# A change to a kernel

A Trainium2 kernel in raw Bass. Each change is traced through the code before it is run; then its result is given, and at the end why.

## The inputs

From the reference program:

~~~python
D_MODEL = 1024
BATCH = 1
SEQ = 512
DEPTH = 1
DEC_BATCH = 8
DEC_SEQ = 4
PAST_LEN = 2048
PAGE_SIZE = 128
HEAD_DIM = 64
ATTN_WIDTH = D_MODEL // 2
N_HEADS = ATTN_WIDTH // HEAD_DIM
CONV_WIDTH = D_MODEL - ATTN_WIDTH
CONV_K = 3
MIX_WIDTH = ATTN_WIDTH + CONV_WIDTH
IN_COLS = 3 * ATTN_WIDTH + 3 * CONV_WIDTH
BRANCHES = ((128, 1), (512, 4), (2048, 16))
W_MAX = 2048
Q_BLOCK = 128
ROPE_THETA = 10000.0
N_EXPERTS = 64
TOP_K = 8
N_GROUPS = 8
TOPK_GROUPS = 4
D_EXPERT = D_MODEL // 4
D_SHARED = D_EXPERT
ROUTED_SCALE = 2.5
MOE_BLOCK = 128
EPS = 1e-6
kernel_name = 'hymba_dilated_conv_moe_step'
_drawn_inputs = setup_inputs
def setup_inputs(seed: int = 0) -> dict:
    key = jax.random.key(seed)
    ks = jax.random.split(key, 24)
    def nrm(k, shape, scale):
        return jax.random.normal(k, shape, jnp.float32) * scale
    d = D_MODEL
    buf = min(W_MAX, PAST_LEN)
    return {
        'x_prompt': nrm(ks[0], (BATCH, SEQ, d), 1.0),
        'x_sample': nrm(ks[1], (DEC_BATCH, DEC_SEQ, d), 1.0),
        'c_prompt': nrm(ks[2], (BATCH, d), 1.0),
        'c_sample': nrm(ks[3], (DEC_BATCH, d), 1.0),
        'cache_k': nrm(ks[4], (DEPTH, DEC_BATCH, buf, N_HEADS, HEAD_DIM), 1.0),
        'cache_v': nrm(ks[5], (DEPTH, DEC_BATCH, buf, N_HEADS, HEAD_DIM), 1.0),
        'state_conv': nrm(ks[6], (DEPTH, DEC_BATCH, CONV_K - 1, CONV_WIDTH), 1.0),
        'w_ada': nrm(ks[7], (DEPTH, d, 6 * d), 0.5 * d ** -0.5),
        'b_ada': nrm(ks[8], (DEPTH, 6 * d), 0.02),
        'w_in': nrm(ks[9], (DEPTH, d, IN_COLS), d ** -0.5),
        'conv_w': nrm(ks[10], (DEPTH, CONV_K, CONV_WIDTH), CONV_K ** -0.5),
        'g_attn_out': 1.0 + nrm(ks[11], (DEPTH, ATTN_WIDTH), 0.02),
        'g_conv_out': 1.0 + nrm(ks[12], (DEPTH, CONV_WIDTH), 0.02),
        'w_out': nrm(ks[13], (DEPTH, MIX_WIDTH, d), MIX_WIDTH ** -0.5),
        'w_router': nrm(ks[14], (DEPTH, d, N_EXPERTS), d ** -0.5),
        'router_bias': nrm(ks[15], (DEPTH, N_EXPERTS), 0.01),
        'w_exp_gate': nrm(ks[16], (DEPTH, N_EXPERTS, d, D_EXPERT), d ** -0.5),
        'w_exp_up': nrm(ks[17], (DEPTH, N_EXPERTS, d, D_EXPERT), d ** -0.5),
        'w_exp_down': nrm(ks[18], (DEPTH, N_EXPERTS, D_EXPERT, d), D_EXPERT ** -0.5),
        'w_sh_gate': nrm(ks[19], (DEPTH, d, D_SHARED), d ** -0.5),
        'w_sh_up': nrm(ks[20], (DEPTH, d, D_SHARED), d ** -0.5),
        'w_sh_down': nrm(ks[21], (DEPTH, D_SHARED, d), D_SHARED ** -0.5),
        'g_final': 1.0 + nrm(ks[22], (d,), 0.02),
    }
def setup_inputs(seed=0):
    import zlib
    import numpy as np
    out = dict(_drawn_inputs(seed))
    spreads = {}
    factors = {'g_attn_out': 3.823, 'g_conv_out': 4.006, 'g_final': 2.812}
    for name, (base, spread) in spreads.items():
        noise = np.random.default_rng([zlib.crc32(name.encode()), seed]).standard_normal(out[name].shape)
        drawn = base * np.exp(spread * noise) if base else spread * noise
        out[name] = jnp.asarray(drawn.astype(out[name].dtype))
    for name, factor in factors.items():
        out[name] = (out[name] * factor).astype(out[name].dtype)
    return out
~~~

## The kernel

This version passes the check below. Parts that the changes do not touch are left out, as marked.

~~~python
import numpy as np
from contextlib import ExitStack
import concourse.bass as bass
from concourse import mybir
F32 = mybir.dt.float32
BF16 = mybir.dt.bfloat16
I32 = mybir.dt.int32
U32 = mybir.dt.uint32
ALU = mybir.AluOpType
ACT = mybir.ActivationFunctionType
AX = mybir.AxisListType
P = 128
D = 1024
KC = D // P
SEQ, DEC_B, DEC_T = 512, 8, 4
NS = DEC_B * DEC_T
NTOK = SEQ + NS
NPT = SEQ // P
NT = NPT + 1
HEADS, HD = 8, 64
W = HEADS * HD
WC = W // P
PAST, WIN = 2048, 512
WIN0 = PAST - WIN
SPARSE = WIN0 // 16
SK = WIN + 4 * SPARSE + NS
NE, TOPK, NGRP, GSZ = 64, 8, 8, 8
# ... lines 28 to 30 left out
LANE = 64
# ... lines 32 to 44 left out
A_SN = 512
A_BD = A_SN + 2 * SK
A_SEL = A_BD + W
A_END = A_SEL + 2 * NS
def rows(t):
# ... lines 50 to 55 left out
def constants():
# ... lines 57 to 95 left out
    half = HD // 2
# ... lines 97 to 105 left out
def layer(nc, io):
    ctx = ExitStack()
    def sem(name):
        return ctx.enter_context(nc.semaphore(name))
    def keep(name, shape, dt=F32):
        return ctx.enter_context(nc.sbuf_tensor("sb_" + name, shape, dt))
    psum = ctx.enter_context(nc.psum_tensor("psum", [P, 8, 512], F32))
    mod_rows = nc.dram_tensor("mod_rows", (1 + DEC_B, 6 * D), F32, kind="Internal").ap()
    h_rows = nc.dram_tensor("h_rows", (NTOK, D), F32, kind="Internal").ap()
    expert_rows = nc.dram_tensor("expert_rows", (NTOK * TOPK, D), F32, kind="Internal").ap()
    cst = keep("cst", [P, C_END])
    stream = keep("stream", [P, 96 * 256])
# ... lines 118 to 124 left out
    stored = sem("stored")
    n_stores = [0]
    def store(eng, dst, src):
        n_stores[0] += 1
        return eng.dma_start(dst, src).then_inc(stored, 16)
    def store_rows(eng, name, src):
        store(eng, io[name + "_prompt"].rearrange("a b (t p) h d -> p (a b t) (h d)", p=P), src[:, 0:NPT, :])
        store(eng, io[name + "_sample"].rearrange("a b t h d -> (a b t) (h d)"), src[0:NS, NPT, :])
    def bc_row(ap_row, n):
        return ap_row.broadcast_to([n, ap_row.shape[1]])
# ... lines 135 to 140 stand in the diff
            return st.enter_context(nc.sbuf_tensor("sb_" + name, shape, dt))
        k_sb, v_sb = keeps["k"], keeps["v"]
        q_sb = attn
        xh = tmp("xh", [P, NT, D])
        hT = tmp("hT", [P, KC, NTOK])
        up = tmp("up", [P, WC, 2 + SEQ])
        us = tmp("us", [P, WC, DEC_B, 2 + DEC_T])
        rope = tmp("rope", [P, 2, NT, HD])
# ... lines 149 to 163 left out
        slots = stream[:, :].rearrange("p (s n) -> p s n", s=6)
        slab = slots[:, 0:3, :].rearrange("p s (k n) -> p s k n", k=2)
        ring = slots[:, 3:6, :].rearrange("p s (k n) -> p s k n", k=KC)
# ... lines 167 to 171 left out
        slab_in = [sem(f"s1_slab{i}") for i in range(3)]
        w_in = [sem(f"s1_w{i}") for i in range(3)]
        slab_used = sem("s1_slab_used")
        cst_in, c_in, bias_in, x_in, small_in = (sem(f"s1_{n}") for n in
                                                 ("cst_in", "c_in", "bias_in", "x_in", "small_in"))
        c_exp, turned, cT_ok = (sem(f"s1_{n}") for n in ("c_exp", "turned", "cT_ok"))
        TURN_C, TURN_STATE, TURN_MOD, TURN_TAIL = 1, 2, 3, 4
        mod_ok, mod_out, mt_ok = (sem(f"s1_{n}") for n in ("mod_ok", "mod_out", "mt_ok"))
        h_ok, hT_ps, hT_a, hT_v = (sem(f"s1_{n}") for n in ("h_ok", "hT_ps", "hT_a", "hT_v"))
        part_ps, part_ok, merged, merge_read = (sem(f"s1_{n}") for n in
                                                ("part_ps", "part_ok", "merged", "merge_read"))
        proj, qk_ok, v_ok = (sem(f"s1_{n}") for n in ("proj", "qk_ok", "v_ok"))
        cmm, hc_ok, gcb_ok = (sem(f"s1_{n}") for n in ("cmm", "hc_ok", "gcb_ok"))
        st_ok, pads = (sem(f"s1_{n}") for n in ("st_ok", "pads"))
        sq_ok, ssq_ps, tail_ok, tail_sb = (sem(f"s1_{n}") for n in
                                           ("sq_ok", "ssq_ps", "tail_ok", "tail_sb"))
        ms_ok, cms_ok, rs_ok = (sem(f"s1_{n}") for n in ("ms_ok", "cms_ok", "rs_ok"))
        v_step = sem("s1_v_step")
        order = [3, 5, 4, 0, 1, 2]
        ada_bank = (1, 2, 7)
        with nc.Block() as block:
            @block.sync
            def _(sp):
                def load_slab(n):
                    if n >= 3:
                        sp.wait_ge(slab_used, n - 2)
                    s, u = n // 4, n % 4
                    src = io["w_ada"][0][2 * u * P:2 * (u + 1) * P, s * 4 * W:(s + 1) * 4 * W]
                    sp.dma_start(slab[:, n % 3], src.rearrange("(k p) n -> p k n", p=P)).then_inc(slab_in[n % 3], 16)
                def load_block(j):
                    if j >= 3:
                        sp.wait_ge(cmm, WC * (j - 2))
                    src = io["w_in"][0][:, order[j] * W:(order[j] + 1) * W]
                    sp.dma_start(ring[:, j % 3], src.rearrange("(k p) n -> p k n", p=P)).then_inc(w_in[j % 3], 16)
                sp.dma_start(c_sb[0:1, :], io["c_prompt"]).then_inc(c_in, 16)
                sp.dma_start(c_sb[1:, :], io["c_sample"]).then_inc(c_in, 16)
                sp.dma_start(cst[:, :], io["cst"]).then_inc(cst_in, 16)
                sp.dma_start(xh[:, 0:NPT, :], io["x_prompt"][0].rearrange("(t p) n -> p t n", p=P)).then_inc(x_in, 16)
                sp.dma_start(xh[0:NS, NPT, :], io["x_sample"].rearrange("b t n -> (b t) n")).then_inc(x_in, 16)
# ... lines 211 to 213 left out
                    load_block(j)
                for n in range(4, 8):
                    load_slab(n)
                load_block(3)
                for n in range(8, 11):
                    load_slab(n)
# ... lines 220 to 225 stand in the diff
                sp.wait_ge(qk_ok, 2 * NPT)
                sp.wait_ge(merge_read, 5)
                store_rows(sp, "k", k_sb)
            @block.gpsimd
            def _(pool):
                pool.memset(mod[:, :, :], 0.0).then_inc(pads, 1)
# ... lines 232 to 234 left out
                pool.dma_start(rope[:, :, :, :], io["rope"].rearrange("p (a t n) -> p a t n", a=2, t=NT)).then_inc(small_in, 16)
                pool.dma_start(state[:, :], io["state_conv"].rearrange("a b t n -> (a b t) n")).then_inc(small_in, 16)
                for j in range(3):
                    pool.dma_start(convw[:, j, :], io["conv_w"][0, j].rearrange("(c p) -> p c", p=P),
                                   allow_slow_non_contiguous=True).then_inc(small_in, 16)
                for j, g in enumerate(("g_attn_out", "g_conv_out")):
                    pool.dma_start(gains[:, j, :], io[g][0].rearrange("(c p) -> p c", p=P),
                                   allow_slow_non_contiguous=True).then_inc(small_in, 16)
                pool.wait_ge(cst_in, 16)
                for ready, dst, src in ((ms_ok, ss[:, 0], ss[:, 1]), (cms_ok, conv_r, cs)):
                    pool.wait_ge(ready, 1)
                    for r, a, b in ((P, 0, NPT), (NS, NPT, NT)):
                        pool.tensor_tensor(dst[0:r, a:b], src[0:r, a:b], cst[0:r, C_POW:C_POW + 1].broadcast_to([r, b - a]), ALU.pow).then_inc(rs_ok, 1)
                pool.wait_ge(rs_ok, 4)
            @block.scalar
            def _(act):
                act.wait_ge(pads, 1)
                bias = io["b_ada"].rearrange("a (s j n) -> a s j n", s=3, j=4)
                for j in range(4):
                    act.dma_start(mod[32 * j:32 * j + 1 + DEC_B, :, :],
                                  bias[:, :, j, :].broadcast_to([1 + DEC_B, 3, W])).then_inc(bias_in, 16)
                act.wait_ge(turned, TURN_C)
                act.activation(c_tmp[0], psum[:, 0, 0:KC * 9], ACT.Exp, scale=-1.0).then_inc(c_exp, 1)
                def normalize(t):
                    r = rows(t)
                    act.activation(xh[0:r, t, :], xh[0:r, t, :], ACT.Copy, scale=ss[0:r, 0, t:t + 1]).then_inc(h_ok, 1)
                def take_hT(t):
                    act.wait_ge(hT_ps, 2 * t + 1)
                    act.copy(hT[:, 0:4, t * P:t * P + rows(t)],
                             psum[:, 3 + (2 * t) % 4, :].rearrange("p (k n) -> p k n", k=4)[:, :, 0:rows(t)]).then_inc(hT_a, 1)
# ... lines 265 to 274 left out
                for k in range(1, KC, 2):
                    act.activation(hT[:, k, 0:SEQ], hT[:, k, 0:SEQ], ACT.Identity, bias=modT[:, 0, k, 0:1],
                                   scale=modT[:, 1, k, 0:1]).then_inc(hT_a, 1)
                def take_part(j):
# ... lines 279 to 281 left out
                    act.copy(part[:, :], psum[:, 5, :]).then_inc(part_ok, 1)
                def take_hc(m):
                    act.wait_ge(cmm, m + 1)
                    act.copy(hcT[:, m, 0:SEQ], psum[:, 3 + m % 2, :]).then_inc(hc_ok, 1)
# ... lines 286 to 294 left out
                act.copy(hcT[:, :, SEQ:], psum[:, 6, 0:WC * NS].rearrange("p (c n) -> p c n", c=WC)).then_inc(merge_read, 1)
# ... lines 296 to 302 left out
                for m in range(WC):
                    act.wait_ge(gcb_ok, WC + m + 1)
                    act.activation(hcT[:, m, :], convT[:, m, :], ACT.Square).then_inc(sq_ok, 1)
                    act.activation(convg[:, m, :], convT[:, m, :], ACT.Copy, scale=gains[:, 1, m:m + 1]).then_inc(sq_ok, 1)
# ... lines 307 to 310 left out
                def take_v(t):
                    act.wait_ge(proj, 2 * NPT + t + 1)
                    act.copy(v_sb[:, t, :], psum[:, (2 * NPT + t) % 3, :]).then_inc(v_ok, 1)
# ... lines 314 to 317 left out
                act.copy(v_sb[0:NS, NPT, :], psum[0:NS, 6, :]).then_inc(v_ok, 1)
# ... lines 319 to 322 left out
            def _(v):
                n_step = [0]
                def step(ins):
                    n_step[0] += 1
                    ins.then_inc(v_step, 1)
                def settle():
                    v.wait_ge(v_step, n_step[0])
# ... lines 330 to 349 left out
                for t in range(NT):
                    v.wait_ge(hT_ps, 2 * t + 2)
                    v.tensor_copy(hT[:, 4:8, t * P:t * P + rows(t)],
                                  psum[:, 3 + (2 * t + 1) % 4, :].rearrange("p (k n) -> p k n", k=4)[:, :, 0:rows(t)]).then_inc(hT_v, 1)
                def add_bias(s):
                    v.wait_ge(slab_used, 4 * s + 4)
# ... lines 356 to 375 left out
                scale, shift = (modT[:, a, :, 1:].unsqueeze(3).broadcast_to([P, KC, DEC_B, DEC_T]) for a in (1, 0))
# ... lines 377 to 444 left out
                for j, dst in ((0, q_sb), (1, k_sb)):
# ... lines 446 to 453 left out
                    for t in range(NPT):
                        n = j * NPT + t
                        v.wait_ge(proj, n + 1)
# ... lines 457 to 463 left out
            def _(pe):
# ... lines 465 to 470 left out
                def modulation(slabs):
                    for n in slabs:
# ... lines 473 to 478 left out
                        last.then_inc(slab_used, 1)
# ... lines 480 to 522 left out
                for t in range(NT):
                    r = rows(t)
                    pe.wait_ge(h_ok, t + 1)
                    for half in range(2):
                        i = 2 * t + half
                        if i >= 4:
                            pe.wait_ge((hT_a, hT_v)[half], t - 1)
# ... lines 530 to 553 left out
                for j in range(3):
# ... lines 555 to 569 left out
                    for t in range(NPT):
# ... lines 571 to 579 left out
                        last.then_inc(proj, 1)
# ... lines 581 to 585 left out
    wout_conv_in, wout_attn_in, shared_in = sem("wout_conv_in"), sem("wout_attn_in"), sem("shared_in")
# ... lines 587 to 594 left out
    def load_down(eng, dst, down, signal):
        eng.dma_start(dst[:, KC * 2 * FE:], down.rearrange("(p k) n -> p (k n)", p=P)).then_inc(signal, 16)
    def stage_2():
# ... lines 598 to 603 left out
        masks = tmp("masks", [P, A_END])
        qT = tmp("qT", [P, WC, SEQ])
        kT = tmp("kT", [P, WC, SEQ])
# ... lines 607 to 609 left out
        pT = tmp("pT", [P, 2, NPT, SEQ])
        nmax = tmp("nmax", [P, 2, NPT * WC])
        den = tmp("den", [P, WC, NPT, 2])
        rden = tmp("rden", [P, NPT, 2, HD])
        mixed = tmp("mixed", [P, SEQ])
        square = tmp("square", [P, SEQ])
        spare = pT[:, :, :, :].rearrange("p h t n -> p (h t n)")
        sp0 = tmp("s_probs", [P, SK])
        spT_of = [spare[:, 9 * P * g:9 * P * (g + 1)].rearrange("p (t n) -> p t n", t=9) for g in range(2)]
        sp_of = (sp0[:, :], spare[:, 18 * P:18 * P + SK])
        s_out = spare[0:NS, 18 * P + SK:18 * P + SK + W]
# ... lines 621 to 633 stand in the diff
        pT_ps, pT_a, pT_v, pv, rden_ok, rden_ps = (sem(f"s2_{n}") for n in ("pT_ps", "pT_a", "pT_v", "pv", "rden_ok", "rden_ps"))
        mixed_ok, sq_ok, sq_ps, sq_read, out_ok, out_ps = (sem(f"s2_{n}") for n in
                                                           ("mixed_ok", "sq_ok", "sq_ps", "sq_read", "out_ok", "out_ps"))
        kt_ps, kt_a, kt_v, ssc = (sem(f"s2_{n}") for n in ("kt_ps", "kt_a", "kt_v", "ssc"))
        ssc_read, sp_ok = (sem(f"s2_{n}") for n in ("ssc_read", "sp_ok"))
        spt_ps, spt_a, spt_v, spv, om_ok, fold = (sem(f"s2_{n}") for n in
                                                  ("spt_ps", "spt_a", "spt_v", "spv", "om_ok", "fold"))
        v_step = sem("s2_v_step")
# ... lines 642 to 664 stand in the diff
                        if kind == "k":
                            sp.wait_ge(kt_ps, 4 * WC * (2 * g + half + 1))
                        else:
                            sp.wait_ge(spv, 2 * g + half + 1)
                    load_phase(sp, j)
                sp.wait_ge(spv, 2)
                w_out = io["w_out"][0].rearrange("(k p) n -> p k n", p=P)
                sp.dma_start(wout[:, WC:, :], w_out[:, WC:, :]).then_inc(wout_conv_in, 16)
                sp.dma_start(wout[:, 0:WC, :], w_out[:, 0:WC, :]).then_inc(wout_attn_in, 16)
                sp.wait_ge(stored, 6 * 16)
            @block.gpsimd
            def _(pool):
                pool.memset(qz[:, :, :, :], 0.0).then_inc(zeroed, 1)
                pool.wait_ge(stored, 4 * 16)
                pool.wait_ge(pv, WC)
                for g in range(2):
                    pool.memset(spT_of[g][:, 8, :], 0.0).then_inc(zeroed, 1)
            @block.scalar
            def _(act):
                for i in range(2 * WC):
                    act.wait_ge(turn_ps, i + 1)
                    act.copy((qT, kT)[i % 2][:, i // 2, :], psum[:, 4 + i % 2, :]).then_inc(turn_ok, 1)
                N = NPT * WC
                def exponents(n):
                    c, i = n // NPT, n % NPT
                    w = (i + 1) * P
                    for h in range(2):
                        act.wait_ge(sc_read, 2 * n + h + 1)
                        act.activation(probs[:, n % 3, h, 0:w], probs[:, n % 3, h, 0:w], ACT.Exp, bias=nmax[:, h, n:n + 1],
                                       scale=-1.0, accum_out=den[:, c, i, h:h + 1]).then_inc(p_ok, 1)
                def take_first_head(n):
# ... lines 696 to 699 left out
                    act.copy(pT[:, 0, 0:i + 1, i * P:(i + 1) * P],
                             psum[:, 4, 0:(i + 1) * P].rearrange("p (t n) -> p t n", n=P)).then_inc(pT_a, 1)
                def keep_pair(c):
                    act.wait_ge(mixed_ok, c + 1)
                    if c:
                        act.wait_ge(sq_ps, c)
# ... lines 706 to 711 stand in the diff
                    if 0 <= n - 1 < N:
# ... lines 713 to 733 stand in the diff
                    act.copy(spT_of[g][:, 0:4, :], psum[:, 3 * g, :].rearrange("p (t n) -> p t n", t=4)).then_inc(spt_a, 1)
                act.wait_ge(out_ps, 1)
                for c in range(WC):
                    last = act.activation(aT[:, c, SEQ:], psum[:, 1, c * NS:(c + 1) * NS], ACT.Copy, scale=gains[:, 0, c:c + 1])
            @block.vector
            def _(v):
                n_step = [0]
                def step(ins):
                    n_step[0] += 1
                    ins.then_inc(v_step, 1)
                def settle():
                    v.wait_ge(v_step, n_step[0])
                v.wait_ge(zeroed, 1)
                v.wait_ge(new_ps, 2)
                for h in range(HEADS):
                    lo = (h % 2) * HD
                    step(v.tensor_copy(qz[lo:lo + HD, h // 2, :, h * DEC_T:(h + 1) * DEC_T],
                                       psum[lo:lo + HD, 6, (h // 2) * NS:(h // 2 + 1) * NS].rearrange("p (b t) -> p b t", b=DEC_B)))
# ... lines 752 to 758 stand in the diff
                    w, a = (i + 1) * P, (NPT - 1 - i) * P
                    if n >= 3:
                        v.wait_ge(pT_ps, 2 * (n - 2))
                    for h in range(2):
                        v.wait_ge(sc, 2 * n + h + 1)
                        v.tensor_tensor_reduce(probs[:, n % 3, h, 0:w], psum[:, 2 * (n % 2) + h, 0:w], masks[:, A_PN + a:A_PN + 512],
                                               -HD ** -0.5, 3e38, ALU.add, ALU.min, nmax[:, h, n:n + 1]).then_inc(sc_read, 1)
                def take_second_head(n):
                    c, i = n // NPT, n % NPT
                    v.wait_ge(pT_ps, 2 * n + 2)
                    if c:
                        v.wait_ge(pv, c)
                    v.tensor_copy(pT[:, 1, 0:i + 1, i * P:(i + 1) * P],
                                  psum[:, 5, 0:(i + 1) * P].rearrange("p (t n) -> p t n", n=P)).then_inc(pT_v, 1)
                def invert(c):
# ... lines 774 to 780 stand in the diff
                    if c:
                        v.wait_ge(sq_ok, 2 * c)
                    step(v.tensor_copy(mixed[:, :], psum[:, 6, :]))
                    settle()
                    v.tensor_tensor(mixed[:, :], psum[:, 7, :], mixed[:, :], ALU.mult).then_inc(mixed_ok, 1)
                def add_squares(c):
                    v.wait_ge(sq_ps, c + 1)
                    if c:
                        settle()
                        step(v.tensor_tensor(attn_sq[:, 0:NPT], attn_sq[:, 0:NPT], psum[:, 7, 0:NPT], ALU.add))
                        settle()
                    else:
# ... lines 793 to 798 stand in the diff
                    if 0 <= n - 1 < N:
                        take_second_head(n - 1)
                    if n % NPT == 0 and 0 < n <= N:
                        invert(n // NPT - 1)
                    if n % NPT == 1 and n > NPT:
# ... lines 804 to 828 stand in the diff
                    sparse, new = (1, 2) if g == 0 else (6, 7)
                    v.wait_ge(spt_ps, g + 1)
                    v.tensor_copy(spT_of[g][0:SPARSE, 4:8, :], psum[0:SPARSE, sparse, :].rearrange("p (t n) -> p t n", t=4)).then_inc(spt_v, 1)
                    v.tensor_copy(spT_of[g][0:NS, 8, :], psum[0:NS, new, 0:P]).then_inc(spt_v, 1)
                take_turned(0)
                take_turned(1)
                v.wait_ge(sp_ok, 2)
                step(v.reciprocal(sden[:, :, 1], sden[:, :, 0]))
                settle()
                for g in range(2):
                    v.wait_ge(spv, 2 * (g + 1))
                    v.scalar_tensor_tensor(om[:, g, :], psum[:, 4 + g, :], sden[:, g, 1:2], masks[:, A_BD:A_BD + W],
# ... lines 841 to 846 left out
            def _(pe):
                for j, src in enumerate((q_sb, k_sb)):
# ... lines 849 to 860 left out
                N = NPT * WC
                def scores(n):
                    c, i = n // NPT, n % NPT
                    if n >= 2:
                        pe.wait_ge(sc_read, 2 * (n - 1))
                    for h in range(2):
                        lo = h * HD
                        pe.matmul(psum[:, 2 * (n % 2) + h, 0:(i + 1) * P], qT[lo:lo + HD, c, i * P:(i + 1) * P],
                                  kT[lo:lo + HD, c, 0:(i + 1) * P], start=True, stop=True).then_inc(sc, 1)
                def turn_pair(n):
                    i = n % NPT
                    pe.wait_ge(p_ok, 2 * n + 2)
                    if n:
                        pe.wait_ge(pT_a, n)
                        pe.wait_ge(pT_v, n)
                    for h in range(2):
                        for t in range(i + 1):
                            last = pe.transpose(psum[:, 4 + h, t * P:(t + 1) * P], probs[:, n % 3, h, t * P:(t + 1) * P], ident)
                        last.then_inc(pT_ps, 1)
                def pair_values(c):
                    pe.wait_ge(pT_a, NPT * (c + 1))
                    pe.wait_ge(pT_v, NPT * (c + 1))
                    if c:
                        pe.wait_ge(mixed_ok, c)
                    for t in range(NPT):
                        for h in range(2):
                            lo = h * HD
                            last = pe.matmul(psum[lo:lo + HD, 6, t * P:], v_sb[:, t, (2 * c + h) * HD:(2 * c + h + 1) * HD],
                                             pT[:, h, t, t * P:], start=(t == 0), stop=(t == NPT - 1), skip_group_check=True)
                    last.then_inc(pv, 1)
                    pe.wait_ge(rden_ok, c + 1)
                    if c:
                        pe.wait_ge(sq_read, c)
                    for i in range(NPT):
                        last = pe.transpose(psum[:, 7, i * P:(i + 1) * P], rden[:, i, :, :].rearrange("p h d -> p (h d)"), ident)
                    last.then_inc(rden_ps, 1)
                def squares(c):
                    pe.wait_ge(sq_ok, 2 * c + 1)
                    for t in range(NPT):
                        last = pe.matmul(psum[:, 7, t:t + 1], square[:, t * P:(t + 1) * P], cst[:, C_ONE:C_ONE + 1],
# ... lines 901 to 917 stand in the diff
                    for b in range(4):
                        if e:
                            pe.wait_ge((kt_a, kt_v)[b % 2], 2 * (e - 1) + b // 2 + 1)
                        for t in range(4):
                            if sparse:
                                last = pe.transpose(psum[:, b, t * SPARSE:(t + 1) * SPARSE],
                                                    keys[b][0:SPARSE, t, c * P:(c + 1) * P], ident[0:SPARSE, 0:SPARSE])
                            else:
                                last = pe.transpose(psum[:, b, t * P:(t + 1) * P], keys[b][:, t, c * P:(c + 1) * P], ident)
                        last.then_inc(kt_ps, 1)
                def key_scores(e):
                    g, sparse, c = e // UNITS, e // WC % 2, e % WC
                    pe.wait_ge(kt_a, 2 * e + 2)
                    pe.wait_ge(kt_v, 2 * e + 2)
# ... lines 932 to 947 stand in the diff
                    for t in range(4):
                        pe.transpose(psum[:, dense, t * P:(t + 1) * P], sp_of[g][:, t * P:(t + 1) * P], ident)
                    for t in range(4):
                        pe.transpose(psum[0:SPARSE, sparse, t * P:(t + 1) * P],
                                     sp_of[g][:, WIN + t * SPARSE:WIN + (t + 1) * SPARSE], ident)
                    pe.transpose(psum[0:NS, new, 0:P], sp_of[g][:, WIN + 4 * SPARSE:], ident).then_inc(spt_ps, 1)
                def values(g):
                    pe.wait_ge(spt_a, g + 1)
                    pe.wait_ge(spt_v, 2 * (g + 1))
                    for half in range(2):
                        rows_ = arrived(pe, "v", g, half)
                        for t in range(4 * half, 4 * half + 4 + half):
                            k = SPARSE if 4 <= t < 8 else P
                            for b in range(4):
                                lo = 32 * b
                                rhs = rows_[b][0:k, t % 4, :] if t < 8 else v_sb[:, NPT, :]
# ... lines 964 to 974 stand in the diff
                values(1)
                pe.wait_ge(om_ok, 2)
                for g in range(2):
                    last = pe.matmul(psum[0:NS, 0, :], masks[:, A_SEL + g * NS:A_SEL + (g + 1) * NS], om[:, g, :],
                                     start=(g == 0), stop=(g == 1))
                last.then_inc(fold, 1)
# ... lines 981 to 985 left out
    def stage_3():
# ... lines 987 to 1007 left out
        bias = tmp("bias", [P, NE])
# ... lines 1009 to 1015 left out
        scores, sel, selm, mask, gate, ra, rb, gpos = (
# ... lines 1017 to 1041 left out
        s = {n: sem("s3_" + n) for n in names}
        h_out = [sem(f"s3_h_out{i}") for i in range(2)]
        gu_in = [sem(f"s3_gu_in{i}") for i in range(2)]
        dn_in = [sem(f"s3_dn_in{i}") for i in range(2)]
        gath = [sem(f"s3_gath{i}") for i in range(2)]
        scat = [sem(f"s3_scat{i}") for i in range(2)]
        ROUNDS = -(-TRIPS // 3)
        v_step = sem("s3_v_step")
# ... lines 1050 to 1052 left out
        def trips(eng):
            eng.wait_ge(s["tab_ok"], 1)
# ... lines 1055 to 1057 left out
        def who(v, i, c):
            b, u, tl = 6 * i + c, c % 3, c % 2
            for j in range(LANES):
                e = expert_of(v, b, j)
                v.tensor_tensor(blk[:, u, :, j:j + 1], gpos[:, :, bass.ds(e, 1)],
                                cst[:, bass.ds(b + C_ROUND, 1)].unsqueeze(1).broadcast_to([P, NT, 1]), ALU.subtract).then_inc(s["blk_ok"], 1)
                v.tensor_copy(pick[:, u, j, :, :].unsqueeze(2), table[:, :, bass.ds(e, 1), :]).then_inc(s["pick_ok"], 1)
            v.wait_ge(s["blk_ok"], LANES * b + LANES)
            v.tensor_tensor(oh[:, u, :, :].rearrange("p t (j n) -> p t j n", j=LANES),
                            lane[:, tl * P:(tl + 1) * P].rearrange("p (j n) -> p j n", j=LANES).unsqueeze(1).broadcast_to([P, NT, LANES, LANE]),
                            blk[:, u, :, :].unsqueeze(3).broadcast_to([P, NT, LANES, LANE]), ALU.is_equal).then_inc(s["oh_ok"], 1)
# ... lines 1069 to 1098 left out
        def take_rows_a(act, b):
            act.wait_ge(s["xt_ps"], 2 * b + 1)
            act.copy(xT[:, 0:4, :], psum[:, 1, :].rearrange("p (k n) -> p k n", k=4)).then_inc(s["xt_a"], 1)
# ... lines 1102 to 1110 left out
        def gate_up_lanes(pe, c):
            gu = [gate_up_of(w) for w in wslot[c % 2]]
            for k in range(KC):
                for j in range(LANES):
                    lo = j * LANE
# ... lines 1116 to 1130 left out
        def down_lanes(pe, c, waits):
            dn = [down_of(w) for w in wslot[c % 2]]
            for n in range(2):
                waits(n)
                for k in range(2):
                    for j in range(LANES):
                        lo = j * LANE
# ... lines 1138 to 1140 left out
        with nc.Block() as block:
            @block.sync
            def _(sp):
                sp.dma_start(x2[:, 0:NPT, :], io["x_prompt"][0].rearrange("(t p) n -> p t n", p=P)).then_inc(s["x_in"], 16)
                sp.dma_start(x2[0:NS, NPT, :], io["x_sample"].rearrange("b t n -> (b t) n")).then_inc(s["x_in"], 16)
# ... lines 1146 to 1148 left out
                sp.dma_start(wr[:, :, :], io["w_router"][0].rearrange("(p k) n -> p k n", p=P)).then_inc(s["small_in"], 16)
                sp.dma_start(bias[:, :], bc_row(io["router_bias"], P)).then_inc(s["small_in"], 16)
                load_gate_up(sp, shared_w, io["w_sh_gate"][0], io["w_sh_up"][0], shared_in)
                load_down(sp, shared_w, io["w_sh_down"][0], shared_in)
                for t in range(NT):
                    sp.wait_ge(s["h2_ok"], t + 1)
                    sp.dma_start(h_rows[t * P:t * P + rows(t), :], work[0:rows(t), 1 + t % 2, :]).then_inc(h_out[t % 2], 16)
# ... lines 1156 to 1193 left out
            def _(pool):
                minus_half = cst[:, C_POW:C_POW + 1]
                def inverse_root(dst, src):
                    n = dst.shape[1]
                    pool.tensor_tensor(dst, src, minus_half[0:dst.shape[0]].broadcast_to([dst.shape[0], n]), ALU.pow).then_inc(s["rs"], 1)
# ... lines 1199 to 1201 left out
                pool.memset(table[:, :, :, :].rearrange("p t e c -> p (t e c)"), 0.0).then_inc(s["zeroed"], 1)
                pool.wait_ge(s["zeroed"], 1)
                for t in range(NT):
                    pool.tensor_copy(table[:, t, :, 0:5],
                                     cst[:, C_LP + 5 * t:C_LP + 5 * t + 5].unsqueeze(1).broadcast_to([P, NE, 5])).then_inc(s["consts_ok"], 1)
# ... lines 1207 to 1211 left out
                pool.memset(cf[:, 0:1152], 0.0).then_inc(s["zeroed"], 1)
                pool.memset(scores, 1.0).then_inc(s["zeroed"], 1)
                for n in range(2):
                    pool.wait_ge(h_out[n], 16 * (3 - n))
                pool.memset(xg[:, :, :], 0.0).then_inc(s["zeroed"], 1)
                last_row, last_expert_row = pool.to_reg(NTOK - 1), pool.to_reg(NTOK * TOPK - 1)
                pool.wait_ge(s["zeroed"], 4)
# ... lines 1219 to 1240 left out
            def _(act):
                def take_norm(t):
                    for half in range(2):
                        act.wait_ge(s["h2_ps"], 2 * t + half + 1)
                        act.copy(h2T[:, 4 * half:4 * half + 4, t * P:t * P + rows(t)],
                                 psum[:, 6 + half, :].rearrange("p (k n) -> p k n", k=4)[:, :, 0:rows(t)]).then_inc(s["h2_sb"], 1)
                def take_conv(t):
# ... lines 1248 to 1251 left out
                    act.activation(work[0:r, 0, :], psum[0:r, 4:6, :].rearrange("p a n -> p (a n)"), ACT.Copy,
                                   scale=conv_r[0:r, t:t + 1]).then_inc(s["tc_ok"], 1)
# ... lines 1254 to 1260 left out
                act.wait_ge(s["zeroed"], 3)
                act.activation(scores[:, 0:NPT, :], psum[:, 1, 0:NPT * NE].rearrange("p (t e) -> p t e", t=NPT), ACT.Exp, scale=-1.0)
                act.activation(scores[0:NS, NPT, :], psum[0:NS, 1, NPT * NE:NT * NE], ACT.Exp, scale=-1.0).then_inc(s["ex_ok"], 1)
# ... lines 1264 to 1269 left out
                def shared_turned(t):
# ... lines 1271 to 1274 left out
                    act.copy(hidT[:, :, 0:r], psum[:, 3, 0:2 * P].rearrange("p (k n) -> p k n", k=2)[:, :, 0:r]).then_inc(s["ht_ok"], 1)
                def shared_out(t):
                    r = rows(t)
                    for n, done in enumerate(("out_lo", "out_hi")):
                        act.wait_ge(s["dn"], 2 * t + n + 1)
                        act.copy(ysh[0:r, t, n * 512:(n + 1) * 512], psum[0:r, 4 + n, :]).then_inc(s[done], 1)
# ... lines 1281 to 1292 left out
                act.dma_start(gfin, bc_row(io["g_final"].unsqueeze(0), P)).then_inc(last_in, 16)
# ... lines 1294 to 1297 left out
                with act.Fori(0, ROUNDS) as i:
                    for h in range(3):
                        with act.If(nb > 3 * i + h):
                            for c in (2 * h, 2 * h + 1):
                                b, u = 6 * i + c, c % 2
                                act.wait_ge(s["ht_ps"], b + 1)
                                act.copy(hidT, psum[:, 3, 0:2 * P].rearrange("p (k n) -> p k n", k=2)).then_inc(s["ht_ok"], 1)
# ... lines 1305 to 1308 left out
                                act.activation(out[:, u, 0:512], psum[:, 4, :], ACT.Copy, scale=now_gate[:, u:u + 1]).then_inc(s["out_lo"], 1)
            @block.vector
            def _(v):
                n_step = [0]
                def step(ins):
                    n_step[0] += 1
                    ins.then_inc(v_step, 1)
                    v.wait_ge(v_step, n_step[0])
# ... lines 1317 to 1346 left out
                def groups():
# ... lines 1348 to 1354 left out
                    hi, lo = every[:, :, 0:8:2], every[:, :, 1:8:2]
# ... lines 1356 to 1503 left out
            def _(pe):
# ... lines 1505 to 1527 left out
                def route(m):
                    r = rows(m)
                    pe.wait_ge(s["h2_ok"], m + 1)
                    for half in range(2):
                        if m:
                            pe.wait_ge(s["h2_sb"], 2 * m - 1 + half)
# ... lines 1534 to 1625 left out
    def stage_4(x2, ysh, gate2, gfin, ss, work):
        ring = stream[:, 0:3 * TOPK * D].rearrange("p (s k n) -> p s k n", s=3, k=TOPK)
# ... lines 1628 to 1635 left out
        with nc.Block() as block:
# ... lines 1637 to 1661 left out
            def _(act):
                for j, t in enumerate(order):
                    act.wait_ge(y_ok, j + 1)
                    dst = (io["y_prompt"][0, t * P:(t + 1) * P, :] if t < NPT else
# ... lines 1666 to 1686 left out
                def step(ins):
                    n_step[0] += 1
                    ins.then_inc(v_step, 1)
                    v.wait_ge(v_step, n_step[0])
# ... lines 1691 to 1713 left out
    kv = ExitStack()
# ... lines 1715 to 1723 left out
_OUTS = {'y_prompt': (1, SEQ, D), 'y_sample': (DEC_B, DEC_T, D),
# ... lines 1725 to 1727 left out
def build(nc, shapes):
    io = {n: nc.dram_tensor(n, s, F32, kind="ExternalInput").ap() for n, s in shapes.items()}
    io |= {n: nc.dram_tensor(n, s, F32, kind="ExternalOutput").ap() for n, s in _OUTS.items()}
# ... lines 1731 to 1741 left out
~~~

## The check

Each version is built for the chip and then run in the instruction-level simulator with its race detector on. The run must end, and the outputs must be finite and agree with the reference within bounds. A version can fail by a data race, a semaphore race, a deadlock, NaN or inf, wrong values, a read of memory that it has not written, or a refusal by the build. The simulator fills memory that was never written with NaN and refuses most reads of bytes that still belong to an earlier tile. The race detector takes semaphore waits and drains, with what follows from them, as order. Queue order serves between TensorE's matmuls and transposes, except in the row-tile case below; on another engine it does not order a compute instruction's write after an earlier compute instruction's read, whatever the distance. It also counts as data races, when nothing orders them, two engines on one PSUM bank and 32-partition quadrant, reads included; two matmuls from different row tiles of one tiling mode into one bank and quadrant; and two Pool instructions in which different Q7 cores both read or both write the same 16 partitions, the cores being counted from each operand's start partition. A wait on an engine's compute instruction covers its earlier compute instructions. Most reads of SBUF or PSUM bytes last written under another tensor's name are refused, padding included.

## Change 1, to the kernel above

~~~diff
--- before.py
+++ after.py
@@ -135,6 +135,18 @@
     def mod_sample(j):
         return mod_rows[1:1 + DEC_B, j * D:(j + 1) * D].unsqueeze(1).broadcast_to([DEC_B, DEC_T, D])
     last_in = sem("last_in")
+    cache_ring = stream[:, :].rearrange("p (s t n) -> p s t n", s=12, t=4)
+    phases = [(kind, g, half) for kind in "kv" for g in range(2) for half in range(2)]
+    row_in = [sem(f"rows{i}") for i in range(3)]
+    def load_phase(eng, j):
+        kind, g, half = phases[j]
+        for b in range(4):
+            c = io["cache_" + kind][0, 4 * g + b].rearrange("r h d -> r (h d)")
+            dst = cache_ring[:, 4 * (j % 3) + b]
+            if half:
+                eng.dma_start(dst[0:SPARSE], c[0:WIN0, :].rearrange("(j s) n -> j s n", s=16)[:, 0:4, :]).then_inc(row_in[j % 3], 16)
+            else:
+                eng.dma_start(dst, c[WIN0:, :].rearrange("(p t) n -> p t n", t=4)).then_inc(row_in[j % 3], 16)
     def stage_1():
         st = ExitStack()
         def tmp(name, shape, dt=F32):
@@ -220,6 +232,11 @@
                 load_block(4)
                 load_slab(11)
                 load_block(5)
+                sp.wait_ge(slab_used, 11)
+                load_phase(sp, 0)
+                sp.wait_ge(slab_used, 12)
+                sp.wait_ge(proj, NPT)
+                load_phase(sp, 1)
                 sp.wait_ge(tail_sb, 1)
                 store(sp, io["conv_prompt"].rearrange("a b t n -> (a b t) n"), tail_rows[0:2, :])
                 store(sp, io["conv_sample"].rearrange("a b t n -> (a b t) n"), tail_rows[2:, :])
@@ -621,13 +638,12 @@
         snm = tmp("s_nm", [P, 2, 4])
         sden = tmp("s_den", [P, 2, 2])
         om = probs[:, 0, :, :]
-        keyT = (qT, kT)
+        early = [pT[:, n, :, :] for n in range(2)]
+        def keyT(e):
+            return (early if e < UNITS else (qT, kT))[e % 2]
         UNITS = 2 * WC
-        ring = stream[:, :].rearrange("p (s t n) -> p s t n", s=12, t=4)
-        phases = [(kind, g, half) for kind in "kv" for g in range(2) for half in range(2)]
         wout = stream[:, 4 * 4096:6 * 4096].rearrange("p (k n) -> p k n", k=KC)
         masks_in = sem("s2_masks_in")
-        row_in = [sem(f"s2_rows{i}") for i in range(3)]
         zeroed, turn_ps, turn_ok, new_ps, new_ok = (sem(f"s2_{n}") for n in
                                                     ("zeroed", "turn_ps", "turn_ok", "new_ps", "new_ok"))
         sc, sc_read, p_ok = (sem(f"s2_{n}") for n in ("sc", "sc_read", "p_ok"))
@@ -642,23 +658,13 @@
         def arrived(eng, kind, g, half):
             j = phases.index((kind, g, half))
             eng.wait_ge(row_in[j % 3], 64 * (j // 3 + 1))
-            return [ring[:, 4 * (j % 3) + b] for b in range(4)]
-        def load_phase(eng, j):
-            kind, g, half = phases[j]
-            for b in range(4):
-                c = io["cache_" + kind][0, 4 * g + b].rearrange("r h d -> r (h d)")
-                dst = ring[:, 4 * (j % 3) + b]
-                if half:
-                    eng.dma_start(dst[0:SPARSE], c[0:WIN0, :].rearrange("(j s) n -> j s n", s=16)[:, 0:4, :]).then_inc(row_in[j % 3], 16)
-                else:
-                    eng.dma_start(dst, c[WIN0:, :].rearrange("(p t) n -> p t n", t=4)).then_inc(row_in[j % 3], 16)
+            return [cache_ring[:, 4 * (j % 3) + b] for b in range(4)]
         with nc.Block() as block:
             @block.sync
             def _(sp):
                 sp.dma_start(masks[:, :], io["masks"]).then_inc(masks_in, 16)
-                for j in range(len(phases)):
-                    if j == 4:
-                        sp.wait_ge(zeroed, 3)
+                for j in range(2, len(phases)):
+                    if j == 5:
                         store_rows(sp, "v", v_sb)
                     if j >= 3:
                         kind, g, half = phases[j - 3]
@@ -706,6 +712,20 @@
                     act.activation(square[:, :], mixed[:, :], ACT.Square).then_inc(sq_ok, 1)
                     act.activation(aT[:, c, 0:SEQ], mixed[:, :], ACT.Copy, scale=gains[:, 0, c:c + 1]).then_inc(sq_ok, 1)
                 act.wait_ge(new_ok, 1)
+                def take_keys(e):
+                    w = 4 * SPARSE if e // WC % 2 else WIN
+                    if e >= 2:
+                        act.wait_ge(ssc, e - 1)
+                    for b in (0, 2):
+                        act.wait_ge(kt_ps, 4 * e + b + 1)
+                        act.copy(keyT(e)[:, b, 0:w], psum[:, b, 0:w]).then_inc(kt_a, 1)
+                def exponent(g):
+                    act.wait_ge(ssc_read, g + 1)
+                    act.activation(sp_of[g], sp_of[g], ACT.Exp, bias=snm[:, g, 2:3], scale=-1.0,
+                                   accum_out=sden[:, g, 0:1]).then_inc(sp_ok, 1)
+                for e in range(UNITS):
+                    take_keys(e)
+                exponent(0)
                 for n in range(N + 2):
                     if n < N:
                         exponents(n)
@@ -713,21 +733,8 @@
                         take_first_head(n - 1)
                     if n % NPT == 1 and n > NPT:
                         keep_pair(n // NPT - 1)
-                def take_keys(e):
-                    w = 4 * SPARSE if e // WC % 2 else WIN
-                    if e >= 2:
-                        act.wait_ge(ssc, e - 1)
-                    for b in (0, 2):
-                        act.wait_ge(kt_ps, 4 * e + b + 1)
-                        act.copy(keyT[e % 2][:, b, 0:w], psum[:, b, 0:w]).then_inc(kt_a, 1)
-                def exponent(g):
-                    act.wait_ge(ssc_read, g + 1)
-                    act.activation(sp_of[g], sp_of[g], ACT.Exp, bias=snm[:, g, 2:3], scale=-1.0,
-                                   accum_out=sden[:, g, 0:1]).then_inc(sp_ok, 1)
-                for e in range(2 * UNITS):
+                for e in range(UNITS, 2 * UNITS):
                     take_keys(e)
-                    if e == UNITS + 1:
-                        exponent(0)
                 exponent(1)
                 for g in range(2):
                     act.wait_ge(spt_ps, g + 1)
@@ -752,7 +759,6 @@
                 step(v.tensor_copy(kTn[:, :, :], psum[:, 7, 0:WC * NS].rearrange("p (c n) -> p c n", c=WC)))
                 settle()
                 v.sem_inc(new_ok, 1)
-                v.wait_ge(masks_in, 16)
                 N = NPT * WC
                 def read_pair(n):
                     i = n % NPT
@@ -774,7 +780,9 @@
                     v.wait_ge(p_ok, 2 * NPT * (c + 1))
                     if c:
                         v.wait_ge(rden_ps, c)
-                    v.reciprocal(rden[:, :, :, :], den[:, c, :, :].unsqueeze(3).broadcast_to([P, NPT, 2, HD])).then_inc(rden_ok, 1)
+                    step(v.reciprocal(den[:, c, :, :], den[:, c, :, :]))
+                    settle()
+                    v.tensor_copy(rden[:, :, :, :], den[:, c, :, :].unsqueeze(3).broadcast_to([P, NPT, 2, HD])).then_inc(rden_ok, 1)
                 def mix(c):
                     v.wait_ge(pv, c + 1)
                     v.wait_ge(rden_ps, c + 1)
@@ -793,6 +801,25 @@
                         step(v.tensor_copy(attn_sq[:, 0:NPT], psum[:, 7, 0:NPT]))
                         settle()
                     v.sem_inc(sq_read, 1)
+                def take_keys(e):
+                    w = 4 * SPARSE if e // WC % 2 else WIN
+                    if e >= 2:
+                        v.wait_ge(ssc, e - 1)
+                    for b in (1, 3):
+                        v.wait_ge(kt_ps, 4 * e + b + 1)
+                        v.tensor_copy(keyT(e)[:, b, 0:w], psum[:, b, 0:w]).then_inc(kt_v, 1)
+                def read_scores(g):
+                    v.wait_ge(ssc, UNITS * (g + 1))
+                    for j, (a, b) in enumerate(((0, WIN), (WIN, SK))):
+                        step(v.tensor_tensor_reduce(sp_of[g][:, a:b], psum[:, 4 + 2 * g + j, 0:b - a],
+                                                    masks[:, A_SN + g * SK + a:A_SN + g * SK + b],
+                                                    -HD ** -0.5, 3e38, ALU.add, ALU.min, snm[:, g, j:j + 1]))
+                    settle()
+                    v.tensor_tensor(snm[:, g, 2:3], snm[:, g, 0:1], snm[:, g, 1:2], ALU.min).then_inc(ssc_read, 1)
+                for e in range(UNITS):
+                    take_keys(e)
+                v.wait_ge(masks_in, 16)
+                read_scores(0)
                 for n in range(N + 4):
                     if n < N:
                         read_pair(n)
@@ -804,25 +831,8 @@
                         mix(n // NPT - 1)
                     if n % NPT == 3 and n > NPT:
                         add_squares(n // NPT - 1)
-                def take_keys(e):
-                    w = 4 * SPARSE if e // WC % 2 else WIN
-                    if e >= 2:
-                        v.wait_ge(ssc, e - 1)
-                    for b in (1, 3):
-                        v.wait_ge(kt_ps, 4 * e + b + 1)
-                        v.tensor_copy(keyT[e % 2][:, b, 0:w], psum[:, b, 0:w]).then_inc(kt_v, 1)
-                def read_scores(g):
-                    v.wait_ge(ssc, UNITS * (g + 1))
-                    for j, (a, b) in enumerate(((0, WIN), (WIN, SK))):
-                        step(v.tensor_tensor_reduce(sp_of[g][:, a:b], psum[:, 4 + 2 * g + j, 0:b - a],
-                                                    masks[:, A_SN + g * SK + a:A_SN + g * SK + b],
-                                                    -HD ** -0.5, 3e38, ALU.add, ALU.min, snm[:, g, j:j + 1]))
-                    settle()
-                    v.tensor_tensor(snm[:, g, 2:3], snm[:, g, 0:1], snm[:, g, 1:2], ALU.min).then_inc(ssc_read, 1)
-                for e in range(2 * UNITS):
+                for e in range(UNITS, 2 * UNITS):
                     take_keys(e)
-                    if e == UNITS:
-                        read_scores(0)
                 read_scores(1)
                 v.wait_ge(zeroed, 3)
                 def take_turned(g):
@@ -901,17 +911,6 @@
                                          start=True, stop=True)
                     last.then_inc(sq_ps, 1)
                 pe.wait_ge(new_ok, 1)
-                for n in range(N + 4):
-                    if n < N:
-                        scores(n)
-                    if n % NPT == 2 and n > NPT:
-                        pair_values(n // NPT - 1)
-                    if 0 <= n - 2 < N:
-                        turn_pair(n - 2)
-                    if n % NPT == 3 and n > NPT:
-                        squares(n // NPT - 1)
-                pe.wait_ge(mixed_ok, WC)
-                pe.wait_ge(sq_read, WC)
                 def turn_keys(e):
                     g, sparse, c = e // UNITS, e // WC % 2, e % WC
                     keys = arrived(pe, "k", g, sparse)
@@ -932,16 +931,36 @@
                     for b in range(4):
                         w, lo = qz[:, c, 4 * g + b, :], 32 * b
                         if sparse:
-                            pe.matmul(psum[lo:lo + 32, 5 + 2 * g, 0:4 * SPARSE], w, keyT[e % 2][:, b, 0:4 * SPARSE],
+                            pe.matmul(psum[lo:lo + 32, 5 + 2 * g, 0:4 * SPARSE], w, keyT(e)[:, b, 0:4 * SPARSE],
                                       start=(c == 0), stop=False, skip_group_check=True)
                         else:
-                            last = pe.matmul(psum[lo:lo + 32, 4 + 2 * g, :], w, keyT[e % 2][:, b, :], start=(c == 0), stop=(c == 3))
+                            last = pe.matmul(psum[lo:lo + 32, 4 + 2 * g, :], w, keyT(e)[:, b, :], start=(c == 0), stop=(c == 3))
                     if sparse:
                         for b in range(4):
                             lo = 32 * b
                             last = pe.matmul(psum[lo:lo + 32, 5 + 2 * g, 4 * SPARSE:4 * SPARSE + NS], qz[:, c, 4 * g + b, :],
                                              kTn[:, c, :], start=False, stop=(c == 3), skip_group_check=True)
                     last.then_inc(ssc, 1)
+                def group_scores(g):
+                    turn_keys(UNITS * g)
+                    for e in range(UNITS * g, UNITS * (g + 1)):
+                        if e + 1 < UNITS * (g + 1):
+                            turn_keys(e + 1)
+                        key_scores(e)
+                group_scores(0)
+                pe.wait_ge(ssc_read, 1)
+                for n in range(N + 4):
+                    if n < N:
+                        scores(n)
+                    if n % NPT == 2 and n > NPT:
+                        pair_values(n // NPT - 1)
+                    if 0 <= n - 2 < N:
+                        turn_pair(n - 2)
+                    if n % NPT == 3 and n > NPT:
+                        squares(n // NPT - 1)
+                pe.wait_ge(mixed_ok, WC)
+                pe.wait_ge(sq_read, WC)
+                group_scores(1)
                 def turn_probs(g):
                     dense, sparse, new = (0, 1, 2) if g == 0 else (3, 6, 7)
                     pe.wait_ge(sp_ok, g + 1)
@@ -964,11 +983,6 @@
                                 last = pe.matmul(psum[lo:lo + 32, 4 + g, :], spT_of[g][0:k, t, lo:lo + 32], rhs,
                                                  start=(t == 0), stop=(t == 8))
                         last.then_inc(spv, 1)
-                turn_keys(0)
-                for e in range(2 * UNITS):
-                    if e + 1 < 2 * UNITS:
-                        turn_keys(e + 1)
-                    key_scores(e)
                 turn_probs(0)
                 values(0)
                 turn_probs(1)
~~~

### Trace

1. Hunks in order.
 - Layer scope: `cache_ring` (a view of `stream`), `phases`, `row_in`, `load_phase`.
 - Stage 1 sync: phases 0 and 1 load after waits on `slab_used` and `proj`.
 - Stage 2 set-up: `keyT(e)` uses halves of `pT` for e<8 and `(qT, kT)` after; the local ring, phases, semaphores and loader go.
 - Stage 2 sync: the loop starts at j=2; the `v` store moves from j==4 to j==5; `sp.wait_ge(zeroed, 3)` goes.
 - Scalar: key copies e=0..7 and `exponent(0)` precede the pair loop.
 - Vector: the `masks_in` wait moves later; `invert` becomes a reciprocal in place plus a copy; `take_keys` and `read_scores(0)` move ahead.
 - TensorE: `group_scores(0)` runs before the pairs, `group_scores(1)` after.

2. Does phase 0 overwrite a live slab? `stream` has 24576 floats: six slots of 4096. Slabs use slots 0-2 and the w_in ring slots 3-5. A phase takes four blocks of 2048, two slots: phase 0 has slots 0,1, phase 1 slots 2,3, phase 2 slots 4,5. Slab 9 is in slot 0, slab 10 in slot 1, slab 11 in slot 2. `sp.wait_ge(slab_used, 11)` covers slabs 0 to 10.

3. Phase 1 needs slab 11 gone (`slab_used` 12) and ring slot 0, which last held block 3 (the q weights). `sp.wait_ge(proj, NPT)` is 4, the fourth prompt tile of j=0. The sample rows' matmuls for that block are in left-out lines; if they precede the t loop, TensorE's in-order completion covers them. Those lines are not guessed at. Phase 2 loads in stage 2, after that block's work. No cycle: `load_slab(11)` and `load_block(5)` are issued before these waits.

4. Slot reuse in stage 2. j=3 waits `kt_ps` 16 (phase 0 turned), j=4 waits 32, j=5 waits 48, j=6 waits 64, j=7 waits `spv` 1. TensorE waits `row_in[0] >= 64` in `turn_keys(0)`..`(3)`, and phase 3 adds to that semaphore only after `kt_ps` 16, so 64 can only mean phase 0. `row_in[1]` and `row_in[2]` follow alike: phase 4 after 32, phase 5 after 48. The view is of the same tensor `stream`, so names agree.

5. Early keys. For e=0, scalar writes `pT[:,0]` blocks 0,2 and vector blocks 1,3; shape [128,4,512] fits `b` and `w`. e=2 reuses it after `ssc` 1, and e=7 reuses `pT[:,1]` after `ssc` 6. Are banks 4,5 free for `key_scores(0)`? Scalar's last q/k turn copies stand before its `take_keys(0)` on the same engine, and TensorE waits `kt_a` 2, which covers them. `qz` and `kTn` stand behind `new_ok`.

6. Passage into the pairs. `scores(0)` writes banks 0,1; `key_scores(7)` has waited `kt_a` and `kt_v` 16. `turn_pair(0)` writes banks 4,5, read by `read_scores(0)`; `pe.wait_ge(ssc_read, 1)` covers that, as vector settles before its increment. Vector writes `pT[:,1]` after `pT_ps`, a TensorE increment later than the early key reads. Scalar's lines 696-699 are hidden, but its `pT[:,0]` copy must follow the transpose it reads. `sp_of[0]` is its own tensor `sp0`, so group 0's exponents survive the pair loop.

7. Group 1: `keyT(8)` is `qT`, written after `kt_ps` 33, behind every `scores(n)` on TensorE. e=9 waits `ssc` 8. Banks 6,7 are guarded by `mixed_ok` WC and `sq_read` WC. `sp_of[1]` in `pT` is written after `ssc` 16, later than all `pair_values`. The memsets of `spT_of[g][:, 8, :]` wait `pv` WC, and vector waits `zeroed` 3 before `take_turned`. No hole here.

8. `invert(c)`: `step(reciprocal)` then `settle()` puts a completed wait between the write and read of `den[:, c]`; `rden` keeps its `rden_ps` wait. `masks_in` is still waited for before `read_scores(0)`, the first vector mask read. SBUF operands only; legal.

9. The removed wait. Pool runs `pool.memset(qz...).then_inc(zeroed, 1)`, `pool.wait_ge(stored, 4 * 16)`, `pool.wait_ge(pv, WC)`, then two memsets bringing `zeroed` to 3. `stored` gets 16 per store: conv two, k two (64 in all), then v two (96). Before the change, sync waited `zeroed` 3 before issuing the v stores, so their increments followed Pool's 64 wait. That line is gone.

10. Does another line order the v stores after that wait? At j=5 `store_rows(sp, "v", v_sb)` is issued before the j=5 wait; the latest passed is `kt_ps` 32 at j=4. That comes from `turn_keys(7)`. Behind it stand `new_ok`, vector's `zeroed` 1 and `turn_ok`. `zeroed` 1 is incremented by the `qz` memset, which is ahead of Pool's `stored` wait. `pv` plays no part, since `group_scores(0)` now runs before every pair. So nothing orders the v stores after the wait.

11. Could the four older stores be known finished when the v stores are issued? Sync's only printed wait on `stored` is the one for 6*16. The Trainium skill's DMA page says completion is not FIFO per issuing engine, and that two DMAs in flight sharing one semaphore can fill each other's count. So 64 can be reached with v increments standing in for part of a conv or k store. Different increments can meet that wait. Whether the end of stage 1's Block drains its DMAs is not shown; an ordering there would close this.

12. Other waits on `stored`: the final 96 is the total of all six and is unambiguous. Both v stores only read `v_sb`, complete in stage 1, so the move makes no data race on it. No hang: Pool's waits are both reachable.

13. Weighing: buffers, banks and slots of the moved key work close. What stays open is the `stored` 64 wait, orphaned by removing `zeroed` 3. Values probably stay right in practice; the fault is one of ordering that the detector reports. Forecast: a semaphore race on `stored`.

Verdict before the run: it fails with a semaphore race (chance of passing: 22 in 100).

### Result

The version failed with a semaphore race.

~~~text
SemaphoreRace: SP (I-1001) increments semaphore 100:stored from 64 to 80 and is not ordered after Pool (I-1026)'s wait for it >= 64, which can be met by SP (I-99) (incremented it to 16), SP (I-100) (incremented it to 32), SP (I-103) (incremented it to 48), SP (I-104) (incremented it to 64) and also by SP (I-100) (incremented it to 32), SP (I-103) (incremented it to 48), SP (I-104) (incremented it to 64) and this update: on hardware the wait may pass after either.
~~~

## Trying a fix

Steps 9 to 11 found this: SP (I-1001) raises `stored` from 64 to 80, unordered after Pool (I-1026)'s wait for 64, which it could meet in place of I-99's 16. The repair must order both v stores after that wait; `zeroed` 3 does, at their new place j == 5.

~~~diff
--- before.py
+++ after.py
@@ -666,4 +666,5 @@
                 for j in range(2, len(phases)):
                     if j == 5:
+                        sp.wait_ge(zeroed, 3)
                         store_rows(sp, "v", v_sb)
                     if j >= 3:
~~~

Pool raises `zeroed` to 3 only after its waits for `stored` 64 and `pv` WC, so both v stores now follow the wait. The new risk is a cycle: the pairs need group 0's keys, phases 0 and 1, already issued. Group 1's keys are in phases 2 and 3, and phase 4 is issued too, so `pv` WC needs nothing behind this wait. A second fault in the left-out lines, hidden by the first, remains possible but seems unlikely. Chance of passing: 88 in 100.

The patched version passed the check.

The run confirms that `sp.wait_ge(zeroed, 3)` at `j == 5` cures the fault and ends without a deadlock; the patched version was not run on a chip. "The repair must order both v stores after that wait" is too strong: order after the four older stores' increments would also do. The patch holds the v stores until the pairs' `pv` WC, giving up their overlap with the pairs. A separate semaphore for the v stores would also do, if each of sync's waits for all six stores, as `stored` 6 * 16, is split between the two semaphores.

## Why change 1 failed

For a wait for at least a count, an increment outside that count is safe when it is ordered after the wait, or after the increments counted; the race message applies this rule. Before the change, the wait for `zeroed` 3 gave the first kind of order. The Trainium skill's DMA page agrees that two in-flight DMAs on one semaphore can fill each other's count. On a chip the wait may therefore pass early; whether bytes would be lost is not settled.

The trace in hindsight. The forecast was right. Steps 9 to 11 decided it, and they hold. Step 11 left open whether the end of stage 1's Block orders the stores; the result shows that nothing there did so for the checker. Step 3 rested on left-out sample-row matmuls and step 6 on the hidden lines of `take_first_head`. The patched version passes with both unchanged, so neither is a fault for this check.

To carry over. When a wait is removed or an increment moved, list the increments whose order may have changed and every wait on their semaphores. For each wait that does not count such an increment, check that the code still orders the increment after that wait, or after all the increments that the wait counts.
